# A change to a kernel

A Trainium2 kernel in raw Bass for eight cores. Each change is traced through the code before it is run; then its result is given, and at the end why.

## The inputs

From the reference program:

~~~python
D_MODEL = 1024
BATCH = 8
SEQ = 2048
DEPTH = 1
DEC_BATCH = 128
DEC_SEQ = 4
HG_HEADS = 4
HG_DK = 128
HG_DV = 128
HG_WIDTH = HG_HEADS * HG_DK
GDN_HEADS = 4
GDN_DK = 128
GDN_DV = 128
GDN_QK = GDN_HEADS * GDN_DK
GDN_V = GDN_HEADS * GDN_DV
CONV_W = 4
CONV_CH = 2 * GDN_QK + GDN_V
MEM_LEN = 256
MEM_HEADS = 4
MEM_HD = 128
MEM_WIDTH = MEM_HEADS * MEM_HD
N_BRANCH = 3
FF_RAW = -(-8 * D_MODEL // 3)
FFN_HIDDEN = -(-FF_RAW // 256) * 256
IN_WIDTH = 4 * HG_WIDTH + CONV_CH + GDN_V + 2 * GDN_HEADS + MEM_WIDTH + N_BRANCH * D_MODEL
CHUNK = 64
EPS = 1e-6
F32 = jnp.float32
def setup_inputs(seed: int = 0) -> dict:
    key = jax.random.key(seed)
    ks = iter(jax.random.split(key, 32))
    def nrm(shape, scale):
        return jax.random.normal(next(ks), shape, F32) * scale
    def gain(shape):
        return 1.0 + nrm(shape, 0.05)
    a_log = jnp.log(jax.random.uniform(next(ks), (DEPTH, GDN_HEADS), F32, 1.0, 16.0))
    dtv = jnp.exp(jax.random.uniform(next(ks), (DEPTH, GDN_HEADS), F32,
                                     math.log(1e-3), math.log(1e-1)))
    dt_bias = dtv + jnp.log(-jnp.expm1(-dtv))
    return {
        "x_prompt": nrm((BATCH, SEQ, D_MODEL), 1.0),
        "x_sample": nrm((DEC_BATCH, DEC_SEQ, D_MODEL), 1.0),
        "mem_prompt": nrm((BATCH, MEM_LEN, D_MODEL), 1.0),
        "cache_mem_k": nrm((DEPTH, DEC_BATCH, MEM_LEN, MEM_HEADS, MEM_HD), 1.0),
        "cache_mem_v": nrm((DEPTH, DEC_BATCH, MEM_LEN, MEM_HEADS, MEM_HD), 1.0),
        "state_hgrn": nrm((DEPTH, DEC_BATCH, HG_HEADS, HG_DK, HG_DV), 0.5),
        "state_gdn": nrm((DEPTH, DEC_BATCH, GDN_HEADS, GDN_DK, GDN_DV), 0.1),
        "state_gdn_conv": nrm((DEPTH, DEC_BATCH, CONV_W - 1, CONV_CH), 1.0),
        "hg_lb_logits": nrm((DEPTH + 1, HG_WIDTH), 0.5),
        "g_pre_mix": gain((DEPTH, D_MODEL)),
        "w_in": nrm((DEPTH, D_MODEL, IN_WIDTH), D_MODEL ** -0.5),
        "w_conv": nrm((DEPTH, CONV_W, CONV_CH), 0.5),
        "a_log": a_log,
        "dt_bias": dt_bias,
        "g_hg_out": gain((DEPTH, HG_WIDTH)),
        "g_gdn_out": gain((DEPTH, GDN_DV)),
        "g_mem": gain((DEPTH, D_MODEL)),
        "w_mem_kv": nrm((DEPTH, D_MODEL, 2 * MEM_WIDTH), D_MODEL ** -0.5),
        "w_br_hg": nrm((DEPTH, HG_WIDTH, D_MODEL), HG_WIDTH ** -0.5),
        "w_br_gdn": nrm((DEPTH, GDN_V, D_MODEL), GDN_V ** -0.5),
        "w_br_mem": nrm((DEPTH, MEM_WIDTH, D_MODEL), MEM_WIDTH ** -0.5),
        "w_out": nrm((DEPTH, D_MODEL, D_MODEL), D_MODEL ** -0.5),
        "g_post_mix": gain((DEPTH, D_MODEL)),
        "g_pre_ffn": gain((DEPTH, D_MODEL)),
        "w_ffn_in": nrm((DEPTH, D_MODEL, 2 * FFN_HIDDEN), D_MODEL ** -0.5),
        "w_ffn_out": nrm((DEPTH, FFN_HIDDEN, D_MODEL), FFN_HIDDEN ** -0.5),
        "g_post_ffn": gain((DEPTH, D_MODEL)),
    }
~~~

## The kernel

This version passes the check below. Parts that the changes do not touch are left out, as marked.

~~~python
import numpy as np
import ml_dtypes
import concourse.bass as bass
import concourse.mybir as mybir
from concourse.ap import AP
from concourse.bass_utils import run_bass_kernel_spmd
F32 = mybir.dt.float32
BF16 = mybir.dt.bfloat16
AF = mybir.ActivationFunctionType
ALU = mybir.AluOpType
NCORES = 8
D = 1024
SEQ = 2048
# ... lines 14 to 23 left out
SB_TOP = 229344
# ... lines 25 to 92 left out
class Eng:
# ... lines 94 to 101 left out
    def up(self, signal):
        stage = signal.split("_")[0] + "_" + self.name
        self.total[stage] = self.total.get(stage, 0) + 1
        if self.dry:
            sem, at = self.counts.setdefault(signal, (stage, []))
            assert sem == stage, signal
            at.append(self.total[stage])
        return self.sems[stage]
    def wait_ge(self, signal, val):
        if self.dry or val <= 0:
            return
        sem = signal
        if signal in self.counts:
            sem, at = self.counts[signal]
            val = at[val - 1]
        else:
            assert signal in self.sems or "ld" in signal or "st" in signal, signal
        if val > self.seen.get(sem, 0):
            self.h.wait_ge(self.sems[sem], val)
            self.seen[sem] = val
# ... lines 122 to 129 left out
class Mem:
    def __init__(self, nc, off):
        self.nc = nc
        self.off = off
        self.n = 0
    def __call__(self, name, shape, dtype):
        per = 2 if dtype == BF16 else 4
        for s in shape[1:]:
            per *= s
        off = (self.off + 31) // 32 * 32
        assert off + per <= SB_TOP, "SBUF overflow: %s (%d bytes at %d)" % (name, per, off)
        self.off = off + per
        return self.nc.alloc_sbuf_tensor_at(name, list(shape), dtype, offset=off)
def emit_program(counts, dry):
    nc = bass.Bass("TRN2", target_bir_lowering=False)
    S = Sems(nc)
# ... lines 146 to 163 left out
    w_out = din("w_out", [D, D])
    g_post_mix = din("g_post_mix", [D])
    w_ffn_in = din("w_ffn_in", [22, 128, 8, 2, 128])
# ... lines 167 to 187 left out
    sb = Mem(nc, SB_BASE)
    cst = sb("cst", [128, NCONST], BF16)
    vec = sb("vec", [128, NVEC], F32)
    rows = sb("rows", [128, 16], F32)
    OFF_W = 28000
    assert sb.off <= OFF_W, sb.off
# ... lines 194 to 239 left out
    def norm_sp(e, pre, bufs, tiles):
        for t, (src, rows, _) in enumerate(tiles):
            e.wait_ge(pre + "xs", t - 2)
            e.h.dma_start(out=bufs[0][t % 3][0:rows, :], in_=src).then_inc(S["%sld%d" % (pre, t % 3)], 16)
    def norm_act(e, pre, bufs, tiles):
# ... lines 245 to 247 left out
        for r in range(n + 1):
            if r >= 1:
# ... lines 250 to 259 left out
                e.h.activation(out=xs[t % 3][0:rows, :], in_=xb[t % 3][0:rows, :], func=AF.Copy,
# ... lines 261 to 266 left out
    def norm_pe(e, pre, bufs, tiles):
        e.wait_ge("ld_cst", 16)
        for t, (_, rows, _) in enumerate(tiles):
# ... lines 270 to 276 left out
    def norm_dve(e, pre, bufs, tiles, gname, dst):
        e.h.memset(bufs[3][:, :], 0.0).then_inc(e.up(pre + "st0"), 1)
        for t, (_, rows, tok0) in enumerate(tiles):
# ... lines 280 to 283 left out
    x_tiles = [(x_prompt[128 * t:128 * t + 128, :], 128, 128 * t) for t in range(16)] + [(x_sample[:, :], 64, SEQ)]
    m_tiles = [(mem_prompt[128 * t:128 * t + 128, :], 128, 128 * t) for t in range(2)]
    sb = Mem(nc, OFF_W)
    wgd = sb("wgd", [128, 8, 2056], BF16)
    whg = sb("whg", [128, 8, 2048], BF16)
    off_dead = sb.off
# ... lines 290 to 298 left out
    off_live = sb.off
# ... lines 300 to 353 left out
    ohs_2 = [sb("ohs%d" % i, [128, 512], BF16) for i in two]
    cvo = Mem(nc, off_dead + 48 * 256)("cvo", [64, 1536], F32)
    OFF_SMP = sb.off
# ... lines 357 to 367 left out
    OFF_SMP_END = sb.off
# ... lines 369 to 451 left out
    def loop_setup_pool(e):
        for i, (c0, c1) in enumerate(WG_COLS):
            e.h.dma_start(out=wgd[:, :, c0:c1], in_=w_in_v[:, :, 2048 + c0:2048 + c1]).then_inc(S["ld_wgd%d" % i], 16)
        for i, (c0, c1) in enumerate(WH_COLS):
# ... lines 456 to 561 left out
    def place_act(e, n, g):
# ... lines 563 to 570 left out
        if n == 16:
            h.activation(out=cx[:, 4 * g:4 * g + 4, :, 3:7],
                         in_=h4(b, 64).rearrange("p c (i t) -> p c i t", i=NS), func=AF.Copy).then_inc(e.up("a_cx"), 1)
        else:
            if n == 15:
                h.activation(out=ccv[:, 4 * g:4 * g + 4, :], in_=h4(b, 128)[:, :, 125:128],
                             func=AF.Copy).then_inc(e.up("a_ccv"), 1)
            h.activation(out=cext[:, 4 * g:4 * g + 4, 3:131], in_=h4(b, 128), func=AF.Copy).then_inc(e.up("a_cx"), 1)
# ... lines 579 to 581 left out
        for half in range(2):
# ... lines 583 to 686 left out
    def a_act(e, n):
# ... lines 688 to 694 left out
        if smp:
            for cb in range(3):
                e.wait_ge("a_pcv", cb + 1)
                h.activation(out=cvo[:, cb * 512:(cb + 1) * 512], in_=bank("cv%d" % cb, n)[0:64, :],
                             func=AF.Copy).then_inc(e.up("a_cvo"), 1)
# ... lines 700 to 705 left out
        h.activation(out=gcol[0:W, :], in_=bank("gt", n)[0:W, 0:12], func=AF.Copy).then_inc(e.up("a_gc"), 1)
# ... lines 707 to 932 left out
    def b_act(e, n):
# ... lines 934 to 939 left out
        h.activation(out=NT[0:T, :, 0:T], in_=PSB[3][0:T, 0:512].rearrange("p (h t) -> p h t", h=4)[:, :, 0:T],
                     func=AF.Copy).then_inc(e.up("b_NT"), 1)
        yield
        cur = 0
        for k in range(1, K):
            yield
            nxt = 1 - cur
            if k < K - 1:
                e.wait_ge("b_lt", 5 * n + k)
                h.activation(out=Tn[nxt][0:T, :, 0:T], in_=h4(PS[4 - k % 2], T, T), func=AF.Copy).then_inc(e.up("b_Tc"), 1)
            e.wait_ge("b_lp", 6 * n + k)
            h.activation(out=(PT_s if smp else PTb[nxt])[0:T, :, 0:T], in_=h4(PS[3 + k % 2], T, T), func=AF.Copy).then_inc(e.up("b_Pc"), 1)
# ... lines 952 to 954 left out
        h.activation(out=(nwT_s if smp else nwT)[:, :, 0:T], in_=h4(PS[7], T), func=AF.Copy,
# ... lines 956 to 960 left out
        h.activation(out=vnew[0:T, :, :], in_=h4(PS[7], 128, T), func=AF.Copy).then_inc(e.up("b_vn"), 1)
# ... lines 962 to 965 left out
        h.activation(out=gSbf[:, :, :], in_=gS32[:, :, :], func=AF.Copy).then_inc(e.up("b_Sbf"), 1)
# ... lines 967 to 1053 left out
    def p_act(e, n):
# ... lines 1055 to 1061 left out
        h.activation(out=of(hv_2, n)[0:W, :], in_=bank("hv", n)[0:W, :], func=AF.Copy).then_inc(e.up("p_v"), 1)
# ... lines 1063 to 1163 left out
        for half in range(2):
# ... lines 1165 to 1189 left out
    def k_act(e, n):
# ... lines 1191 to 1197 left out
        h.activation(out=(ktok_s if smp else ktok)[0:T, :, :], in_=PSB[BANK["hk", n]][0:T, 0:512].rearrange("p (h d) -> p h d", h=4),
                     func=AF.Copy).then_inc(e.up("k_ktok"), 1)
# ... lines 1200 to 1203 left out
        for b in range(2):
            e.wait_ge("k_S2", 2 * n + b + 1)
            h.activation(out=hSbf[:, :, :], in_=hS32[:, :, :], func=AF.Copy).then_inc(e.up("k_Sb"), 1)
# ... lines 1207 to 1293 left out
    wbr = Mem(nc, OFF_W)("wbr", [128, 3, 4, D], BF16)
    wq = Mem(nc, OFF_W + 24576)("wmq", [128, 8, 512], BF16)
    wg = [Mem(nc, 60896 + 6144 * fc if fc < 6 else 131552 + 6144 * (fc - 6))("wgate%d" % fc, [128, 8, 3, 128], BF16)
# ... lines 1297 to 1299 left out
    mrgT = Mem(nc, OFF_MRG)("mrgT", [128, 8, NTOK], BF16)
    sb = Mem(nc, OFF_MRG)
    memnT = sb("memnT", [128, 8, MEM], BF16)
    mxs = [sb("mxs%d" % i, [128, D], BF16) for i in range(2)]
    wkv = Mem(nc, 112128)("wkv", [128, 8, 1024], BF16)
    mnst = Mem(nc, 128512)("mnst", [128, 96], F32)
    sb = Mem(nc, 131552)
    m_bufs = ([sb("mxt%d" % i, [128, D], F32) for i in range(2)], mxs, mxs, mnst)
    OFF_STREAM = 143840
    sb = Mem(nc, OFF_STREAM)
# ... lines 1310 to 1314 left out
    OFF_ST = sb.off
    gS0 = sb("gS0", [128, 4, 4, 128], F32)
    hS0 = sb("hS0", [128, 4, 4, 128], F32)
    OFF_SB = sb.off
    S0bf = sb("S0bf", [128, 4, 4, 128], BF16)
    OFF_VM = sb.off
    gvnm = sb("gvnm", [64, 4, 512], BF16)
    hvm = sb("hvm", [64, 4, 512], BF16)
    Vc = Mem(nc, OFF_ST)("mVc", [128, 4, 2, 512], BF16)
    KcT = Mem(nc, OFF_ST + 8192)("mKcT", [128, 4, 4, 256], BF16)
    Kc = Mem(nc, OFF_SB)("mKc", [128, 4, 2, 512], BF16)
    kvo = Mem(nc, OFF_VM)("mkvo", [128, 2, 2, 512], F32)
    Pv = Mem(nc, OFF_VM + 4096)("mPv", [16, 4, 256], BF16)
    qz = Mem(nc, OFF_VM + 6144)("mqz", [128, 4, 16, 16], BF16)
# ... lines 1329 to 1341 left out
    OFF_VN = sb.off
    vnT = sb("vnT", [128, 4, 64], BF16)
    OFF_OS = sb.off
# ... lines 1345 to 1348 left out
    ogS = Mem(nc, OFF_VN)("ogS", [128, 256], BF16)
    ohS = Mem(nc, OFF_OS)("ohS", [128, 256], BF16)
    ETv = sb("mETv", [128, 4, 2, 16], BF16)
    omemS = sb("omemS", [128, 4, 64], BF16)
    assert sb.off <= OFF_SMP, (sb.off, OFF_SMP)
# ... lines 1354 to 1400 left out
    def kv_pool(e):
# ... lines 1402 to 1412 left out
        for b, wsrc in enumerate((w_br_hg, w_br_gdn, w_br_mem)):
# ... lines 1414 to 1437 left out
    def kv_act(e):
# ... lines 1439 to 1444 left out
        for hd in range(4):
            e.wait_ge("m_pk", hd + 1)
            h.activation(out=KT[:, hd, :], in_=PS[hd % 2][:, 0:MEM], func=AF.Copy).then_inc(e.up("m_kt"), 1)
        for mt in range(2):
            for kv in range(2):
                e.wait_ge("m_pkv", 2 * mt + kv + 1)
                h.activation(out=kvo[:, kv, mt, :], in_=PS[2 + kv][:, :], func=AF.Copy).then_inc(e.up("m_kvo"), 1)
# ... lines 1452 to 1546 left out
    def merge_out_act(e, i):
        t0, W = gw(i // 8)
        e.wait_ge("g_ad", 2 * i + 2)
        e.h.activation(out=mrgT[:, i % 8, t0:t0 + W], in_=acc[i % 2][:, 0:W], func=AF.Copy, scale=0.5).then_inc(e.up("g_mo"), 1)
# ... lines 1551 to 1640 left out
    def mem_act(e, g):
        h = e.h
        for heads in mem_steps(g):
            for hd, j, r in heads:
                if r == 0:
                    e.wait_ge("m_q", j + 1)
                    e.wait_ge("m_s", j - 1)
                    h.activation(out=mqT[j % 2][:, :], in_=mb("q", j)[:, 0:256], func=AF.Copy,
# ... lines 1649 to 1657 left out
                if r == 5:
                    e.wait_ge("m_tr", j + 1)
                    e.wait_ge("m_o", j - 1)
                    h.activation(out=ET[j % 2][:, :, :].rearrange("p c t -> p (c t)"), in_=mbb("t", j)[:, 0:512],
                                 func=AF.Copy).then_inc(e.up("m_ET"), 1)
# ... lines 1663 to 1706 left out
    def hst_act(e, u):
        h = e.h
        for r in range(10):
            if r < 2:
                e.wait_ge("ld_hs", 16 * (u + 1))
                e.wait_ge("bs_o", u)
                for ii in (2 * r, 2 * r + 1):
                    h.activation(out=S0bf[:, ii, :, :], in_=hS0[:, ii, :, :], func=AF.Copy).then_inc(e.up("ks_c"), 1)
            elif r < 4:
# ... lines 1716 to 1721 left out
                for ii in (2 * r - 4, 2 * r - 3):
                    i = 4 * u + ii
                    h.activation(out=hvm[0:64, ii, :], in_=hv_2[2][0:64, :], func=AF.Copy,
                                 scale=bmf[0:64, i:i + 1]).then_inc(e.up("ks_vm"), 1)
            elif r == 4:
                e.wait_ge("ks_o", u + 1)
                h.activation(out=oSh[:, :, 16 * u:16 * u + 16], in_=mb("ho", u)[:, 0:64].rearrange("p (h t) -> p h t", h=4),
                             func=AF.Copy).then_inc(e.up("ks_oc"), 1)
# ... lines 1730 to 1792 left out
    def gst_act(e, u):
# ... lines 1794 to 1796 left out
        for r in range(13):
            if r < 2:
                e.wait_ge("ld_gs", 16 * (u + 1))
                e.wait_ge("ks_o", u + 1)
                for ii in (2 * r, 2 * r + 1):
                    h.activation(out=S0bf[:, ii, :, :], in_=gS0[:, ii, :, :], func=AF.Copy).then_inc(e.up("bs_c"), 1)
            elif r == 3:
                e.wait_ge("bs_u", u + 1)
                e.wait_ge("m_z", 3)
                h.activation(out=vnT[:, :, 16 * u:16 * u + 16], in_=mb("gu", u)[:, 0:64].rearrange("p (h t) -> p h t", h=4),
                             func=AF.Copy).then_inc(e.up("bs_vt"), 1)
            elif 5 <= r < 7:
                e.wait_ge("bs_tr", u + 1)
                e.wait_ge("bs_S", 4 * u)
                for ii in (2 * r - 10, 2 * r - 9):
                    i = 4 * u + ii
                    h.activation(out=gvnm[0:64, ii, :], in_=mbb("gt", u)[0:64, 0:512], func=AF.Copy,
                                 scale=bmf[0:64, i:i + 1]).then_inc(e.up("bs_vm"), 1)
            elif r == 8:
                e.wait_ge("bs_o", u + 1)
                h.activation(out=oSg[:, :, 16 * u:16 * u + 16], in_=mb("go", u)[:, 0:64].rearrange("p (h t) -> p h t", h=4),
                             func=AF.Copy).then_inc(e.up("bs_oc"), 1)
# ... lines 1819 to 1835 left out
        for r in range(13):
            if 1 <= r < 5:
                i = 4 * u + r - 1
                e.wait_ge("bs_c", i + 1)
                h.tensor_tensor(out=gS0[:, r - 1, :, :], in0=gS0[:, r - 1, :, :],
                                in1=AP(eGbc_s, 4 * i + 3, [[256, 128], [64, 4], [0, 128]]),
                                op=ALU.mult).then_inc(e.up("bs_m"), 1)
            yield
    def nrm_pe(e):
        h = e.h
        b = muse(e, "qs", 0)
        e.wait_ge("ld_xns", 16)
        for hd in range(4):
            for k in range(8):
                ins = h.matmul(b[:, hd * 64:hd * 64 + 64], lhsT=wq[:, k, hd * 128:(hd + 1) * 128], rhs=xnS[:, k, :],
                               start=(k == 0), stop=(k == 7))
        ins.then_inc(e.up("v_q"), 1)
        yield
        b = muse(e, "gn", 0)
        e.wait_ge("n_sg", 1)
        h.matmul(b[:, 0:256], lhsT=ones, rhs=sqS[:, :], start=True, stop=False)
        h.matmul(b[:, 0:256], lhsT=ones, rhs=sqq_2[2][:, :], start=False, stop=True).then_inc(e.up("n_mg"), 1)
        yield
        b = muse(e, "hn", 0)
        e.wait_ge("n_sh", 1)
        h.matmul(b[:, 0:256], lhsT=ones, rhs=sqS[:, :]).then_inc(e.up("n_mh"), 1)
        yield
    def nrm_act(e):
        h = e.h
        flat = lambda t: t[:, :, :].rearrange("p h t -> p (h t)")
        e.wait_ge("v_q", 1)
        e.wait_ge("v_z", 1)
        for ii in range(4):
            h.activation(out=AP(qz, ii * 20, [[1024, 128], [256, 4], [64, 4], [1, 4]]),
                         in_=mb("qs", 0)[:, 0:256].rearrange("p (h q t) -> p h q t", h=4, q=4)[:, :, :, 4 * ii:4 * ii + 4],
                         func=AF.Copy, scale=-SC).then_inc(e.up("v_qz"), 1)
        e.wait_ge("bs_oc", 4)
        h.activation(out=sqS[:, :], in_=flat(oSg), func=AF.Square, scale=1.0 / OSC).then_inc(e.up("n_sg"), 1)
        yield
        e.wait_ge("n_mg", 1)
        h.activation(out=sqS[:, :], in_=flat(oSh), func=AF.Square).then_inc(e.up("n_sh"), 1)
        h.activation(out=lnvS[:, :], in_=mb("gn", 0)[:, 0:256], func=AF.Ln, scale=OSC * OSC / 128,
                     bias=512.0 * EPS * EPS).then_inc(e.up("n_lg"), 1)
        e.wait_ge("n_lg", 1)
        h.activation(out=lnvS[:, :], in_=lnvS[:, :], func=AF.Exp, scale=-0.5).then_inc(e.up("n_eg"), 1)
        e.wait_ge("n_mh", 1)
        e.wait_ge("n_og", 1)
        h.activation(out=lnvS[:, :], in_=mb("hn", 0)[:, 0:256], func=AF.Ln, scale=1.0 / 128, bias=EPS).then_inc(e.up("n_lh"), 1)
        e.wait_ge("n_lh", 1)
        h.activation(out=lnvS[:, :], in_=lnvS[:, :], func=AF.Exp, scale=-0.5).then_inc(e.up("n_eh"), 1)
        yield
        yield
    def nrm_dve(e):
        h = e.h
        flat = lambda t: t[:, :, :].rearrange("p h t -> p (h t)")
        yield
        e.wait_ge("n_eg", 1)
        h.tensor_tensor(out=lnvS[:, :], in0=flat(oSg), in1=lnvS[:, :], op=ALU.mult).then_inc(e.up("n_g1"), 1)
        e.wait_ge("n_g1", 1)
        h.scalar_tensor_tensor(out=ogS[:, :], in0=lnvS[:, :], scalar=vc("gghalf"), in1=flat(zsg_2[2]),
                               op0=ALU.mult, op1=ALU.mult).then_inc(e.up("n_og"), 1)
        yield
        e.wait_ge("n_eh", 1)
        h.tensor_tensor(out=lnvS[:, :], in0=flat(oSh), in1=lnvS[:, :], op=ALU.mult).then_inc(e.up("n_h1"), 1)
        e.wait_ge("n_h1", 1)
        h.tensor_tensor(out=ohS[:, :], in0=lnvS[:, :], in1=thg_2[2][:, :], op=ALU.mult).then_inc(e.up("n_oh"), 1)
        yield
    def cache_pool(e, u):
        h = e.h
        def load_k(u):
            h.dma_start(out=Kc[:, :, :, :], in_=ck_v[:, 4 * u:4 * u + 4, :, :]).then_inc(S["ld_kc"], 16)
        if u == 0:
            e.wait_ge("ks_u", 16)
            h.memset(qz[:, :, :, :], 0.0).then_inc(e.up("v_z"), 1)
            e.wait_ge("bs_S", 16)
            load_k(0)
            e.wait_ge("st_gs", 64)
        e.wait_ge("v_o", u)
        h.dma_start(out=Vc[:, :, :, :], in_=cv_v[:, 4 * u:4 * u + 4, :, :]).then_inc(S["ld_vc"], 16)
        for s in range(22):
# ... lines 1916 to 1921 stand in the diff
        for s in range(22):
            if 8 <= s < 12:
                i = 4 * u + s - 8
                muse(e, "kt", i)
                e.wait_ge("ld_kc", 16 * (u + 1))
                for hd in range(4):
                    for c in range(2):
                        ins = h.transpose(out=mbb("kt", i)[:, hd * 256 + c * 128:hd * 256 + c * 128 + 128],
                                          in_=Kc[:, s - 8, c, hd * 128:(hd + 1) * 128], identity=ident)
                ins.then_inc(e.up("v_tr"), 1)
            if s == 13:
                e.wait_ge("v_kc", 4 * u + 4)
                e.wait_ge("v_qz", 4)
                for p in range(2):
                    b = muse(e, "sc%d" % p, u)
                    for hl in range(2):
                        hd = 2 * p + hl
                        for ii in range(4):
                            ins = h.matmul(b[0:16, hl * 256:(hl + 1) * 256], lhsT=qz[:, hd, 4 * u + ii, :],
                                           rhs=KcT[:, ii, hd, :], start=(ii == 0), stop=(ii == 3))
                    ins.then_inc(e.up("v_s"), 1)
            if s == 17:
                muse(e, "pt", u)
                e.wait_ge("v_P", u + 1)
                for hd in range(4):
                    for c in range(2):
                        ins = h.transpose(out=mbb("pt", u)[:, hd * 32 + c * 16:hd * 32 + c * 16 + 16],
                                          in_=Pv[0:16, hd, c * 128:(c + 1) * 128], identity=C("ident", 16, 16))
                ins.then_inc(e.up("v_pt"), 1)
            if s == 20:
                b = muse(e, "vo", u)
                e.wait_ge("ld_vc", 16 * (u + 1))
                e.wait_ge("v_ET", u + 1)
                for hd in range(4):
                    for ii in range(4):
                        for c in range(2):
                            ins = h.matmul(b[:, hd * 16 + 4 * ii:hd * 16 + 4 * ii + 4], lhsT=Vc[:, ii, c, hd * 128:(hd + 1) * 128],
                                           rhs=ETv[:, hd, c, 4 * ii:4 * ii + 4], start=(c == 0), stop=(c == 1))
                ins.then_inc(e.up("v_o"), 1)
            yield
    def cache_act(e, u):
        h = e.h
        for s in range(22):
            if 9 <= s < 13:
                i = 4 * u + s - 9
                e.wait_ge("v_tr", i + 1)
                e.wait_ge("v_s", 2 * u)
                if u == 0:
                    e.wait_ge("st_hs", 64)
                h.activation(out=KcT[:, s - 9, :, :].rearrange("p h m -> p (h m)"), in_=mbb("kt", i)[:, 0:1024],
                             func=AF.Copy).then_inc(e.up("v_kc"), 1)
            if s == 15:
                e.wait_ge("v_mn", 2 * u + 2)
                e.wait_ge("v_pt", u)
                e.wait_ge("m_z", 2)
                for hd in range(4):
                    c0 = 4 * u + hd
                    h.activation(out=Pv[0:16, hd, :], in_=mb("sc%d" % (hd // 2), u)[0:16, (hd % 2) * 256:(hd % 2) * 256 + 256],
                                 func=AF.Exp, scale=-1.0, bias=sden[0:16, 16 + c0:17 + c0],
                                 accum_out=sden[0:16, c0:c0 + 1]).then_inc(e.up("v_ex"), 1)
            if s == 18:
                e.wait_ge("v_pt", u + 1)
                e.wait_ge("v_o", u)
                h.activation(out=ETv[:, :, :, :].rearrange("p h c t -> p (h c t)"), in_=mbb("pt", u)[:, 0:128],
                             func=AF.Copy).then_inc(e.up("v_ET"), 1)
            yield
    def cache_dve(e, u):
        h = e.h
        for s in range(22):
            if s == 14:
                for p in range(2):
                    c0 = 16 + 4 * u + 2 * p
                    e.wait_ge("v_s", 2 * u + p + 1)
                    e.wait_ge("m_z", 2)
                    h.tensor_reduce(out=sden[0:16, c0:c0 + 2], in_=mb("sc%d" % p, u)[0:16, :].rearrange("p (c m) -> p c m", c=2),
                                    axis=mybir.AxisListType.X, op=ALU.min).then_inc(e.up("v_mn"), 1)
            if s == 16:
                e.wait_ge("v_ex", 4 * u + 4)
                h.reciprocal(out=sden[0:16, 32 + 4 * u:36 + 4 * u], in_=sden[0:16, 4 * u:4 * u + 4]).then_inc(e.up("v_rc"), 1)
                e.wait_ge("v_rc", u + 1)
                h.tensor_tensor(out=Pv[0:16, :, :], in0=Pv[0:16, :, :], in1=bc_free(sden[0:16, 32 + 4 * u:36 + 4 * u], 256),
                                op=ALU.mult).then_inc(e.up("v_P"), 1)
            if s == 21:
                e.wait_ge("v_o", u + 1)
                h.tensor_copy(out=omemS[:, :, 16 * u:16 * u + 16],
                              in_=mb("vo", u)[:, 0:64].rearrange("p (h t) -> p h t", h=4)).then_inc(e.up("v_om"), 1)
            yield
    def nothing(e, *_):
        return
        yield
    def groups(e, merge, mem, hst, gst, nrm, cache):
        weave(mem(e, 0))
        for g in range(9):
            parts = [merge(e, g)]
            if g < 7:
                parts.append(mem(e, g + 1))
            if g < 4:
                parts.append(hst(e, g))
                parts.append(gst(e, g))
            elif g < 8:
                if g == 4:
                    parts.append(nrm(e))
                parts.append(cache(e, g - 4))
            weave(*parts[1:], parts[0])
    OFF_H = OFF_W
    OFF_H_END = OFF_H + 17 * 4096
    assert OFF_H_END <= OFF_MRG
    OFF_HNT = SB_TOP - 33792
# ... lines 2030 to 2036 stand in the diff
    ojk = sb("ojk", [128, D], BF16)
    ojunk = sb("ojunk", [128, 512], BF16)
    ohs = [sb("ohs%d" % i, [128, D], BF16) for i in range(2)]
    ostat = sb("ostat", [128, 100], F32)
    assert sb.off <= OFF_ST
    def merge_done(e):
        e.wait_ge("g_mo", 72)
# ... lines 2044 to 2060 stand in the diff
        for t, (src, rows, _) in enumerate(x_tiles):
            e.wait_ge("o_h", t - 1)
            e.h.dma_start(out=oxt[t % 2][0:rows, :], in_=src).then_inc(S["ld_ox%d" % (t % 2)], 16)
            if t >= 2:
                e.h.dma_start(out=h_d[128 * t - 256:128 * t - 128, :], in_=hall[:, t - 2, :]).then_inc(S["st_h"], 16)
        e.wait_ge("o_h", 17)
        e.h.dma_start(out=h_d[15 * 128:16 * 128, :], in_=hall[:, 15, :]).then_inc(S["st_h"], 16)
        e.h.dma_start(out=h_d[16 * 128:16 * 128 + 64, :], in_=hall[0:64, 16, :]).then_inc(S["st_h"], 16)
    def out_pe(e):
        h = e.h
        merge_done(e)
        e.wait_ge("ld_wo", 128)
        for r in range(19):
            if r < 17:
                _, rows, tok0 = x_tiles[r]
                for half in range(2):
                    i = 2 * r + half
# ... lines 2078 to 2084 stand in the diff
                rows = x_tiles[t][1]
                e.wait_ge("o_hs", t + 1)
                e.wait_ge("o_hn", t - 1)
                for k in range(8):
                    ins = h.transpose(out=PSB[4 + t % 2][:, k * 128:k * 128 + rows],
                                      in_=ohs[t % 2][0:rows, k * 128:(k + 1) * 128], identity=C("ident", rows, rows))
                ins.then_inc(e.up("o_tr"), 1)
    def out_act(e):
        h = e.h
        merge_done(e)
        e.wait_ge("o_st0", 1)
        for r in range(18):
            if r < 17:
                rows = x_tiles[r][1]
                for half in range(2):
                    i = 2 * r + half
                    e.wait_ge("o_pm", i + 1)
                    e.wait_ge("o_sq", i)
                    h.activation(out=ojunk[0:rows, :], in_=PS[i % 4][0:rows, :], func=AF.Square,
                                 accum_out=ostat[0:rows, i:i + 1]).then_inc(e.up("o_sq"), 1)
                e.wait_ge("o_sum", r + 1)
                h.activation(out=ostat[0:rows, 40 + r:41 + r], in_=ostat[0:rows, 40 + r:41 + r], func=AF.Ln,
                             scale=1.0 / D, bias=EPS).then_inc(e.up("o_r1"), 1)
                e.wait_ge("o_r1", r + 1)
                h.activation(out=ostat[0:rows, 40 + r:41 + r], in_=ostat[0:rows, 40 + r:41 + r], func=AF.Exp,
                             scale=-0.5).then_inc(e.up("o_rs"), 1)
            if r >= 1:
                t = r - 1
                rows = x_tiles[t][1]
                e.wait_ge("o_h", t + 1)
                h.activation(out=ojk[0:rows, :], in_=hall[0:rows, t, :], func=AF.Square,
                             accum_out=ostat[0:rows, 60 + t:61 + t]).then_inc(e.up("o_s2"), 1)
                e.wait_ge("o_s2", t + 1)
                h.activation(out=ostat[0:rows, 80 + t:81 + t], in_=ostat[0:rows, 60 + t:61 + t], func=AF.Ln,
                             scale=1.0 / D, bias=EPS).then_inc(e.up("o_r2"), 1)
# ... lines 2120 to 2135 stand in the diff
                h.tensor_tensor(out=ostat[0:rows, 40 + r:41 + r], in0=ostat[0:rows, 2 * r:2 * r + 1],
                                in1=ostat[0:rows, 2 * r + 1:2 * r + 2], op=ALU.add).then_inc(e.up("o_sum"), 1)
                e.wait_ge("o_rs", r + 1)
                for half in range(2):
                    h.scalar_tensor_tensor(out=hall[0:rows, r, half * 512:(half + 1) * 512],
                                           in0=PS[(2 * r + half) % 4][0:rows, :], scalar=ostat[0:rows, 40 + r:41 + r],
                                           in1=gpm[0:rows, half * 512:(half + 1) * 512], op0=ALU.mult,
                                           op1=ALU.mult).then_inc(e.up("o_gm"), 1)
            if r >= 2:
                t = r - 2
                _, rows, tok0 = x_tiles[t]
                e.wait_ge("o_tr", t + 1)
                src = PSB[4 + t % 2][:, 0:1024].rearrange("p (k t) -> p k t", k=8)[:, :, 0:rows]
                h.tensor_tensor(out=hnT[:, :, tok0:tok0 + rows], in0=src, in1=bc_free(vc("g_pre_ffn", 0, 8), rows),
                                op=ALU.mult).then_inc(e.up("o_hn"), 1)
    TGS = [(0, 512), (512, 512), (1024, 512), (1536, 512), (2048, 64)]
# ... lines 2152 to 2167 stand in the diff
        e.wait_ge("st_h", 16 * 17)
# ... lines 2169 to 2175 stand in the diff
            h.dma_start(out=wfo[:, j, :], in_=w_ffn_out[128 * j:128 * j + 128, :]).then_inc(S["ld_wfo"], 16)
        for t in range(17):
            rows = x_tiles[t][1]
            e.wait_ge("f_yg", 2 * t + 2)
            e.wait_ge("ld_hx%d" % (t % 2), 16 * (t // 2 + 1))
            h.tensor_tensor(out=fyt[t % 2][0:rows, :], in0=fyt[t % 2][0:rows, :], in1=fhx[t % 2][0:rows, :],
                            op=ALU.add).then_inc(e.up("f_y"), 1)
    def ffn_sp(e):
        out_done(e)
        e.h.dma_start(out=gpf[:, :], in_=g_post_ffn.partition_broadcast(128)).then_inc(S["ld_gpf"], 16)
        for t in range(2):
            e.h.dma_start(out=fhx[t][:, :], in_=h_d[128 * t:128 * t + 128, :]).then_inc(S["ld_hx%d" % t], 16)
        for t in range(17):
            e.wait_ge("f_y", t + 1)
            dst = y_prompt[128 * t:128 * t + 128, :] if t < 16 else y_sample[:, :]
            e.h.dma_start(out=dst, in_=fyt[t % 2][0:x_tiles[t][1], :]).then_inc(S["st_y%d" % (t % 2)], 16)
            if t + 2 < 17:
                rows = x_tiles[t + 2][1]
                e.h.dma_start(out=fhx[t % 2][0:rows, :],
                              in_=h_d[128 * (t + 2):128 * (t + 2) + rows, :]).then_inc(S["ld_hx%d" % (t % 2)], 16)
        e.wait_ge("st_y0", 16 * 9)
        e.wait_ge("st_y1", 16 * 8)
    def ffn_pe(e):
        h = e.h
        out_done(e)
        i = 0
        for j in range(22):
            wb = wfi[j % 3]
            e.wait_ge("ld_wfi%d" % (j % 3), 16 * (j // 3 + 1))
            for (s0, W) in TGS:
                par = i % 2
                e.wait_ge("f_s2", i - 1)
                for k in range(8):
                    ins = h.matmul(PS[2 * par][:, 0:W], lhsT=wb[:, k, 0, :], rhs=hnT[:, k, s0:s0 + W],
                                   start=(k == 0), stop=(k == 7))
                ins.then_inc(e.up("f_g"), 1)
                e.wait_ge("f_a", i - 1)
                for k in range(8):
                    ins = h.matmul(PS[2 * par + 1][:, 0:W], lhsT=wb[:, k, 1, :], rhs=hnT[:, k, s0:s0 + W],
                                   start=(k == 0), stop=(k == 7))
                ins.then_inc(e.up("f_u"), 1)
                i += 1
        e.wait_ge("ld_wfo", 16 * 22)
        for t in range(17):
            rows = x_tiles[t][1]
            if t == 16:
                e.wait_ge("f_a", i)
            else:
                e.wait_ge("f_a", i - 4 + t // 4)
            for half in range(2):
                e.wait_ge("f_yg", 2 * (t - 2) + half + 1)
                for j in range(22):
                    ins = h.matmul(PS[4 + 2 * (t % 2) + half][0:rows, :], lhsT=actT[:, j, 128 * t:128 * t + rows],
                                   rhs=wfo[:, j, half * 512:(half + 1) * 512], start=(j == 0), stop=(j == 21))
                ins.then_inc(e.up("f_o"), 1)
    def ffn_act(e):
        h = e.h
        out_done(e)
        i = 0
        for j in range(22):
            for (s0, W) in TGS:
                e.wait_ge("f_g", i + 1)
                e.wait_ge("f_s2", i)
                h.activation(out=fth[:, 0:W], in_=PS[2 * (i % 2)][:, 0:W], func=AF.Tanh, scale=0.5).then_inc(e.up("f_th"), 1)
                i += 1
        for t in range(17):
            rows = x_tiles[t][1]
            e.wait_ge("f_st0", t + 1)
            for half in range(2):
                e.wait_ge("f_o", 2 * t + half + 1)
                e.wait_ge("f_sq", 2 * t + half)
                h.activation(out=fjunk[0:rows, :], in_=PS[4 + 2 * (t % 2) + half][0:rows, :], func=AF.Square,
                             accum_out=fstat[0:rows, half:half + 1]).then_inc(e.up("f_sq"), 1)
            e.wait_ge("f_sum", t + 1)
            h.activation(out=fstat[0:rows, 3:4], in_=fstat[0:rows, 2:3], func=AF.Ln, scale=1.0 / D,
                         bias=EPS).then_inc(e.up("f_ln"), 1)
            e.wait_ge("f_ln", t + 1)
            h.activation(out=fstat[0:rows, 3:4], in_=fstat[0:rows, 3:4], func=AF.Exp, scale=-0.5).then_inc(e.up("f_rs"), 1)
    def ffn_dve(e):
        h = e.h
        out_done(e)
        i = 0
        for j in range(22):
            for (s0, W) in TGS:
                par = i % 2
                e.wait_ge("f_th", i + 1)
                e.wait_ge("f_a", i)
                h.scalar_tensor_tensor(out=s2[:, 0:W], in0=fth[:, 0:W], scalar=1.0, in1=PS[2 * par][:, 0:W],
                                       op0=ALU.add, op1=ALU.mult).then_inc(e.up("f_s2"), 1)
                e.wait_ge("f_u", i + 1)
                e.wait_ge("f_s2", i + 1)
                h.scalar_tensor_tensor(out=actT[:, j, s0:s0 + W], in0=s2[:, 0:W], scalar=0.5, in1=PS[2 * par + 1][:, 0:W],
                                       op0=ALU.mult, op1=ALU.mult).then_inc(e.up("f_a"), 1)
                i += 1
        e.wait_ge("ld_gpf", 16)
        for t in range(17):
            rows = x_tiles[t][1]
            e.wait_ge("f_yg", 2 * t)
            e.wait_ge("f_rs", t)
            h.memset(fstat[:, :], 0.0).then_inc(e.up("f_st0"), 1)
            e.wait_ge("f_sq", 2 * t + 2)
            h.tensor_tensor(out=fstat[0:rows, 2:3], in0=fstat[0:rows, 0:1], in1=fstat[0:rows, 1:2],
                            op=ALU.add).then_inc(e.up("f_sum"), 1)
            e.wait_ge("f_rs", t + 1)
            if t >= 2:
                e.wait_ge("st_y%d" % (t % 2), 16 * (t // 2))
            for half in range(2):
                h.scalar_tensor_tensor(out=fyt[t % 2][0:rows, half * 512:(half + 1) * 512],
                                       in0=PS[4 + 2 * (t % 2) + half][0:rows, :], scalar=fstat[0:rows, 3:4],
                                       in1=gpf[0:rows, half * 512:(half + 1) * 512], op0=ALU.mult,
                                       op1=ALU.mult).then_inc(e.up("f_yg"), 1)
    with nc.Block() as block_:
        @block_.tensor
        def _(h):
            e = Eng(h, "pe", S, counts, dry)
            loop_setup_pe(e)
            loop(e, a_pe, b_pe, p_pe, k_pe)
            kv_pe(e)
            groups(e, merge_pe, mem_pe, hst_pe, gst_pe, nrm_pe, cache_pe)
            out_pe(e)
            ffn_pe(e)
        @block_.scalar
        def _(h):
            e = Eng(h, "act", S, counts, dry)
            setup_act(e)
            loop_setup_act(e)
            loop(e, a_act, b_act, p_act, k_act)
            kv_act(e)
            groups(e, merge_act, mem_act, hst_act, gst_act, nrm_act, cache_act)
            out_act(e)
            ffn_act(e)
        @block_.vector
        def _(h):
            e = Eng(h, "dve", S, counts, dry)
            loop_setup_dve(e)
            loop(e, a_dve, b_dve, p_dve, k_dve)
            kv_dve(e)
            groups(e, merge_dve, mem_dve, hst_dve, gst_dve, nrm_dve, cache_dve)
            out_dve(e)
            ffn_dve(e)
        @block_.gpsimd
        def _(h):
            e = Eng(h, "pool", S, counts, dry)
            loop_setup_pool(e)
# ... lines 2320 to 2326 stand in the diff
        def _(h):
            e = Eng(h, "sp", S, counts, dry)
            setup_sp(e)
            loop_setup_sp(e)
            loop_sp(e)
            mg_sp(e)
            out_sp(e)
            ffn_sp(e)
    return nc
def build_program():
    counts = {}
    emit_program(counts, True)
    return emit_program(counts, False)
_PROG = []
def _get_prog():
    if not _PROG:
        _PROG.append(build_program())
    return _PROG[0]
def pack_vecs(inputs):
    v = np.zeros((128, NVEC_IN), np.float32)
    def put(name, a):
        a = np.asarray(a, dtype=np.float32)
        v[0:a.shape[1], VC[name]:VC[name] + a.shape[0]] = a.T
    put("g_pre_mix", inputs["g_pre_mix"][0].reshape(8, 128))
    put("g_mem", inputs["g_mem"][0].reshape(8, 128))
    put("g_hg", inputs["g_hg_out"][0].reshape(4, 128))
    put("g_gdn", inputs["g_gdn_out"][0].reshape(1, 128))
    put("l0", inputs["hg_lb_logits"][0].reshape(4, 128))
    put("l1", inputs["hg_lb_logits"][1].reshape(4, 128))
    put("g_pre_ffn", inputs["g_pre_ffn"][0].reshape(8, 128))
    put("w_conv", inputs["w_conv"][0].reshape(48, 128))
    return v
def pack_ffn_in(w):
    return w.reshape(8, 128, 2, 22, 128).transpose(3, 1, 0, 2, 4)
def pack_gate(w):
    return w[:, 4616:7688].reshape(8, 128, 3, 8, 128).transpose(3, 1, 0, 2, 4)
def kernel(**inputs):
    nc = _get_prog()
    f = lambda a: np.ascontiguousarray(np.asarray(a, dtype=np.float32))
    inputs = {k: np.asarray(v) for k, v in inputs.items()}
    vecs = pack_vecs(inputs)
    w_ffn_in = f(pack_ffn_in(inputs["w_ffn_in"][0]))
    w_gate = f(pack_gate(inputs["w_in"][0]))
    rows = np.zeros(16, np.float32)
    rows[0:4] = inputs["dt_bias"][0]
    rows[8:12] = inputs["a_log"][0]
    in_maps = []
    for c in range(NCORES):
        sl = slice(NS * c, NS * c + NS)
        m = {
            "x_prompt": f(inputs["x_prompt"][c]),
            "x_sample": f(inputs["x_sample"][sl]).reshape(NS * TS, D),
            "mem_prompt": f(inputs["mem_prompt"][c]),
            "cache_mem_k": f(inputs["cache_mem_k"][0, sl]).reshape(NS, MEM, 512),
            "cache_mem_v": f(inputs["cache_mem_v"][0, sl]).reshape(NS, MEM, 512),
            "state_hgrn": f(inputs["state_hgrn"][0, sl]),
            "state_gdn": f(inputs["state_gdn"][0, sl]),
            "state_gdn_conv": f(inputs["state_gdn_conv"][0, sl]),
            "vecs": vecs,
            "w_in": f(inputs["w_in"][0]),
            "w_mem_kv": f(inputs["w_mem_kv"][0]),
            "w_br_hg": f(inputs["w_br_hg"][0]),
            "w_br_gdn": f(inputs["w_br_gdn"][0]),
            "w_br_mem": f(inputs["w_br_mem"][0]),
            "w_out": f(inputs["w_out"][0]),
            "g_post_mix": f(inputs["g_post_mix"][0]),
            "w_ffn_in": w_ffn_in,
            "w_gate": w_gate,
            "w_ffn_out": f(inputs["w_ffn_out"][0]),
            "g_post_ffn": f(inputs["g_post_ffn"][0]),
            "consts": CONST_ARR,
            "rows": rows,
        }
        in_maps.append(m)
    res = run_bass_kernel_spmd(nc, in_maps, core_ids=list(range(NCORES)))
    R = res.results
    yp = np.stack([R[c]["y_prompt"] for c in range(NCORES)], 0)
    ys = np.concatenate([R[c]["y_sample"].reshape(NS, TS, D) for c in range(NCORES)], 0)
    mk = np.stack([R[c]["new_mem_k"].reshape(MEM, 4, 128) for c in range(NCORES)], 0)[None]
    mv = np.stack([R[c]["new_mem_v"].reshape(MEM, 4, 128) for c in range(NCORES)], 0)[None]
# ... lines 2407 to 2413 left out
~~~

## The check

Each version is built for the chip and then run in the instruction-level simulator with its race detector on. The run must end, and the outputs must be finite and agree with the reference within bounds. A version can fail by a data race, a semaphore race, a deadlock, NaN or inf, wrong values, a read of memory that it has not written, or a refusal by the build. The simulator fills memory that was never written with NaN and refuses most reads of bytes that still belong to an earlier tile.

## Change 1, to the kernel above

~~~diff
--- before.py
+++ after.py
@@ -1916,6 +1916,11 @@
             if s == 13 and u < 3:
                 e.wait_ge("v_tr", 4 * u + 4)
                 load_k(u + 1)
+            if s == 14 and u == 3:
+                e.wait_ge("v_tr", 16)
+                e.wait_ge("v_s", 8)
+                for k in range(8):
+                    h.dma_start(out=wo_2[k // 4][:, k % 4, :], in_=w_out[128 * k:128 * k + 128, :]).then_inc(S["ld_wo"], 16)
             yield
     def cache_pe(e, u):
         h = e.h
@@ -2030,7 +2035,7 @@
     h_d = nc.dram_tensor("h_spill", [17 * 128, D], F32).ap()
     hall = Mem(nc, OFF_H)("hall", [128, 17, D], F32)
     hnT = Mem(nc, OFF_HNT)("hnT", [128, 8, NTOK], BF16)
-    wo = Mem(nc, OFF_ST)("wo", [128, 8, D], BF16)
+    wo_2 = [Mem(nc, OFF_ST + 8192)("wo0", [128, 4, D], BF16), Mem(nc, OFF_SB)("wo1", [128, 4, D], BF16)]
     sb = Mem(nc, OFF_STREAM)
     gpm = sb("gpm", [128, D], F32)
     oxt = [sb("oxt%d" % i, [128, D], F32) for i in range(2)]
@@ -2044,17 +2049,14 @@
     def out_pool(e):
         h = e.h
         merge_done(e)
+        for j in range(2):
+            h.dma_start(out=wfi[j][:, :, :, :], in_=w_ffn_in[j]).then_inc(S["ld_wfi%d" % j], 16)
         for t in range(17):
             rows = x_tiles[t][1]
             e.wait_ge("o_gm", 2 * t + 2)
             e.wait_ge("ld_ox%d" % (t % 2), 16 * (t // 2 + 1))
             h.tensor_tensor(out=hall[0:rows, t, :], in0=hall[0:rows, t, :], in1=oxt[t % 2][0:rows, :],
                             op=ALU.add).then_inc(e.up("o_h"), 1)
-    def out_load_pool(e):
-        e.wait_ge("v_o", 4)
-        e.wait_ge("v_s", 8)
-        for k in range(8):
-            e.h.dma_start(out=wo[:, k, :], in_=w_out.rearrange("(k p) c -> p k c", p=128)[:, k, :]).then_inc(S["ld_wo"], 16)
     def out_sp(e):
         merge_done(e)
         e.h.dma_start(out=gpm[:, :], in_=g_post_mix.partition_broadcast(128)).then_inc(S["ld_gpm"], 16)
@@ -2078,7 +2080,7 @@
                     e.wait_ge("o_gm", i - 3)
                     for k in range(8):
                         ins = h.matmul(PS[i % 4][0:rows, :], lhsT=mrgT[:, k, tok0:tok0 + rows],
-                                       rhs=wo[:, k, half * 512:(half + 1) * 512], start=(k == 0), stop=(k == 7))
+                                       rhs=wo_2[k // 4][:, k % 4, half * 512:(half + 1) * 512], start=(k == 0), stop=(k == 7))
                     ins.then_inc(e.up("o_pm"), 1)
             if r >= 2:
                 t = r - 2
@@ -2120,16 +2122,19 @@
                 e.wait_ge("o_r2", t + 1)
                 h.activation(out=ostat[0:rows, 80 + t:81 + t], in_=ostat[0:rows, 80 + t:81 + t], func=AF.Exp,
                              scale=-0.5).then_inc(e.up("o_rt"), 1)
-                e.wait_ge("o_rt", t + 1)
-                e.wait_ge("o_tr", t - 1)
-                h.activation(out=ohs[t % 2][0:rows, :], in_=hall[0:rows, t, :], func=AF.Copy,
-                             scale=ostat[0:rows, 80 + t:81 + t]).then_inc(e.up("o_hs"), 1)
     def out_dve(e):
         h = e.h
         merge_done(e)
         h.memset(ostat[:, :], 0.0).then_inc(e.up("o_st0"), 1)
         e.wait_ge("ld_gpm", 16)
         for r in range(19):
+            if 1 <= r < 18:
+                t = r - 1
+                rows = x_tiles[t][1]
+                e.wait_ge("o_rt", t + 1)
+                e.wait_ge("o_tr", t - 1)
+                h.tensor_scalar(out=ohs[t % 2][0:rows, :], in0=hall[0:rows, t, :], scalar1=ostat[0:rows, 80 + t:81 + t],
+                                scalar2=None, op0=ALU.mult).then_inc(e.up("o_hs"), 1)
             if r < 17:
                 rows = x_tiles[r][1]
                 e.wait_ge("o_sq", 2 * r + 2)
@@ -2152,16 +2157,17 @@
     sb = Mem(nc, OFF_H)
     wfo = sb("wfo", [128, 22, D], BF16)
     actT = sb("actT", [128, 22, NTOK], BF16)
-    wfi = [sb("wfi%d" % i, [128, 8, 2, 128], BF16) for i in range(3)]
-    s2 = sb("fs2", [128, 512], F32)
+    wfi = [Mem(nc, off)("wfi%d" % i, [128, 8, 2, 128], BF16) for i, off in enumerate((166016, 190432, 170112))]
+    sb = Mem(nc, 174208)
     gpf = sb("gpf", [128, D], F32)
     fth = sb("fth", [128, 512], F32)
     fyt = [sb("fyt%d" % i, [128, D], F32) for i in range(2)]
-    assert sb.off <= OFF_HNT
+    assert sb.off <= 190432
     sb = Mem(nc, SB_BASE)
     fhx = [sb("fhx%d" % i, [128, D], F32) for i in range(2)]
     fjunk = sb("fjunk", [128, 512], BF16)
     fstat = sb("fstat", [128, 8], F32)
+    s2 = sb("fs2", [128, 512], F32)
     assert sb.off <= OFF_H
     def out_done(e):
         e.wait_ge("o_hn", 17)
@@ -2169,7 +2175,7 @@
     def ffn_pool(e):
         h = e.h
         out_done(e)
-        for j in range(22):
+        for j in range(2, 22):
             e.wait_ge("f_u", 5 * (j - 2))
             h.dma_start(out=wfi[j % 3][:, :, :, :], in_=w_ffn_in[j]).then_inc(S["ld_wfi%d" % (j % 3)], 16)
         for j in range(22):
@@ -2320,7 +2326,6 @@
             loop(e, a_pool, none, p_pool, none)
             kv_pool(e)
             groups(e, merge_pool, nothing, hst_pool, gst_pool, nothing, cache_pool)
-            out_load_pool(e)
             out_pool(e)
             ffn_pool(e)
         @block_.sync
~~~

### Trace

1. Hunks in order.
   - `cache_pool`: at `s == 14 and u == 3`, waits on `v_tr` 16 and `v_s` 8, then eight DMAs of `w_out` into `wo_2`, `ld_wo` += 16 each.
   - `wo` (16384 bytes at OFF_ST) becomes `wo0` at OFF_ST+8192 and `wo1` at OFF_SB, 8192 bytes each.
   - `out_pool`: loads `wfi[0]` and `wfi[1]` right after `merge_done`. `out_load_pool`, with its waits `v_o` 4 and `v_s` 8, is removed, as is its call.
   - `out_pe`: rhs becomes `wo_2[k // 4][:, k % 4, ...]`.
   - `out_act`: the `ohs` copy leaves, with its waits `o_rt` t+1 and `o_tr` t-1. `out_dve` gains it as a `tensor_scalar` at the head of iteration r, with t = r-1.
   - FFN layout: `wfi` at 166016, 190432 and 170112; `gpf`, `fth`, `fyt` from 174208; `s2` moves to the SB_BASE area.
   - `ffn_pool`: its load loop starts at j = 2.

2. `wo_2` placement. `gS0` and `hS0` are 4·4·128·4 = 8192 bytes each, so OFF_SB = OFF_ST+16384. `KcT` is 4·4·256·2 = 8192 bytes at OFF_ST+8192, exactly `wo0`. `Kc` is 8192 bytes at OFF_SB, exactly `wo1`. Can the DMAs overwrite live cache data? The last reads of `Kc` are the transposes ending in `v_tr` 16; the last reads of `KcT` are the score matmuls ending in `v_s` 8. Both are waited on directly before the loads. `Vc` at OFF_ST is no longer covered by `wo`, so `v_o` is not needed for it. `out_pe` waits `ld_wo` 128 = 8·16, the full count. The float32-to-bf16 cast is issued from GpSimd, where the Trainium skill's DMA page places casting DMAs. These bytes are in order.

3. Pool blocking at s = 14. PE posts `v_s` 8 at s = 13 of u = 3, after `v_kc` 16 from ACT's s = 12. The pool's position is later than all of them in the cache strand. Whether a merge step on PE needs a later pool step depends on `weave` and `merge_pool`, which are left out.

4. Early `wfi` loads. `merge_done` is `e.wait_ge("g_mo", 72)`. The last eight `g_mo` belong to group 8, woven after cache u = 3 on every engine that calls `groups`. PE's group-8 matmuls follow its `v_o` 4 matmuls, and matmuls complete in program order per the Trainium skill's TensorE page. DVE also waits `v_o` 4 in `cache_dve` before group 8. The exact waits inside merge are not printed, but nothing printed puts a `Vc`, `Pv` or `qz` read after group 8.
   Bytes: the out-stage buffers take 4096+8192+2048+1024+4096+400 = 19856 from 143840, ending at 163696, asserted ≤ OFF_ST. `wfi[0]` is 166016–170112 and `wfi[1]` is 190432–194528. They miss `wo0`/`wo1` when OFF_ST lies in 161920–165856. OFF_ST itself comes from lines left out, so this stays unproved.

5. FFN layout in bytes. `wfo` is 28000–73056 and `actT` adds 22·2112·2 = 92928, ending at 165984. `wfi[0]` ends at 170112 and `wfi[2]` at 174208. `gpf` ends at 178304, `fth` at 180352, `fyt` at 188544, which is ≤ 190432. `wfi[1]` ends at 194528, below OFF_HNT = 229344-33792 = 195552. Nothing overlaps. `s2` ends at SB_BASE+8192+1024+32+2048 = SB_BASE+11296, which must be ≤ 28000; SB_BASE is not printed. `s2` is first written after `out_done`, when the constants in the SB_BASE area have no printed reader left.

6. `wfi` counts. j = 0 and 1 give `ld_wfi0` and `ld_wfi1` 16 each. j = 2 waits `f_u` 0; j = 3 waits `f_u` 5, when PE has finished the five groups of j = 0. The counts match PE's `16 * (j // 3 + 1)`.

7. The moved `ohs` operation. Operands are legal: float32 SBUF input, a `[rows, 1]` float32 scalar, bf16 SBUF output. `o_tr` t-1 guards the reuse of `ohs[t % 2]`. Does its new place in DVE's order fit ACT's order? ACT's iteration r first does, for r < 17, two squares and `e.wait_ge("o_sum", r + 1)`, then `o_r1` and `o_rs`; only afterwards, for r ≥ 1, come `o_h`, `o_s2`, `o_r2` and `o_rt` for t = r-1. DVE's iteration r now begins with `e.wait_ge("o_rt", t + 1)`, that is `o_rt` r, and only afterwards posts `o_sum` r+1.

8. First trips by hand. `up` folds signals into `o_act` and `o_dve`.
   - r = 0, ACT: `o_sq` brings `o_act` to 1 and 2, then ACT waits for `o_sum` 1.
   - r = 0, DVE: `o_st0` makes `o_dve` 1; there is no `ohs` block; `o_sum` makes it 2. ACT posts `o_r1` (3) and `o_rs` (4). DVE posts two `o_gm`, so `o_dve` = 4. Pool adds and posts `o_h` 1.
   - r = 1, ACT: after `o_pm` 3 and 4, `o_sq` brings `o_act` to 5 and 6. ACT then waits `o_sum` 2. In DVE's program order `o_hs` 1 is value 5 and `o_sum` 2 is value 6, so ACT waits for `o_dve` ≥ 6.
   - r = 1, DVE: it waits `o_rt` 1. In ACT's order `o_r1` is 7, `o_rs` 8, `o_s2` 9, `o_r2` 10 and `o_rt` 11, so DVE waits for `o_act` ≥ 11.
   `o_act` stands at 6 and `o_dve` at 4, and each engine's next increment lies behind its own wait.

9. Could another engine break the cycle? Only ACT raises `o_act` and only DVE raises `o_dve`, and each takes its instructions in order. In the old order the `o_rt` wait stood on ACT itself, after `o_sum`, so DVE never needed `o_rt` before posting `o_sum`. A middle trip, r = 8, has the same shape: `o_sum` 9 behind `o_rt` 8 on DVE, `o_rt` 8 behind `o_sum` 9 on ACT. Only r = 17 lacks it, because `r < 17` skips ACT's `o_sum` wait; execution never gets there. PE at r = 2 stops on `o_hs` 1, and every engine's `out_done` then waits for `o_hn`.

10. Ranking. The ACT–DVE cycle at r = 1 of the out stage is met on every schedule. OFF_ST, SB_BASE and the weave rest on lines left out and show no printed fault. The forecast is that the kernel stops there, with ACT on `o_sum` 2 and DVE on `o_rt` 1.

Verdict before the run: it deadlocks (chance of passing: 2 in 100).

### Result

The version deadlocked.

~~~text
DeadlockException: Deadlock detected!
simulate(): machine quiescent with 5 timeline(s) still parked — deadlock:
  Core 0: DVE waits for ACT, ACT waits for DVE.
  Core 0: DVE is stuck at I-23608 (EventSemaphore, just before kernel.py:2136): o_act (Sem198) is 6 and must be >= 11. ACT I-19933 (Activation, kernel.py:2108) would add 1, but comes 1 instruction after I-19932, where ACT is stuck; 112 more instructions would add to it.
  Core 0: ACT is stuck at I-19932 (EventSemaphore, just before kernel.py:2108): o_dve (Sem173) is 4 and must be >= 6. DVE I-23609 (TensorScalarPtr, kernel.py:2136) would add 1, but comes 1 instruction after I-23608, where DVE is stuck; 81 more instructions would add to it.
  Core 0: PL is stuck at I-25616 (EventSemaphore, just before kernel.py:2058): o_dve (Sem173) is 4 and must be >= 8. DVE I-23609 (TensorScalarPtr, kernel.py:2136) would add 1, but comes 1 instruction after I-23608, where DVE is stuck; 81 more instructions would add to it.
  Core 0: PE is stuck at I-13795 (EventSemaphore, just before kernel.py:2091): o_dve (Sem173) is 4 and must be >= 5. DVE I-23609 (TensorScalarPtr, kernel.py:2136) would add 1, but comes 1 instruction after I-23608, where DVE is stuck; 81 more instructions would add to it.
  Core 0: SP is stuck at I-26012 (EventSemaphore, just before kernel.py:2065): o_pool (Sem199) is 1 and must be >= 2. PL I-25618 (TensorTensor, kernel.py:2058) would add 1, but comes 2 instructions after I-25616, where PL is stuck; 15 more instructions would add to it.
~~~

## Trying a fix

Steps 7 to 9 found this: DVE's wait for `o_act` 11 is `o_rt` 1, and ACT's wait for `o_dve` 6 is `o_sum` 2. PE, Pool and SP only follow. The moved block must stand after `o_sum` in its iteration; here it goes after `o_gm` too, still on DVE.

~~~diff
--- before.py
+++ after.py
@@ -2129,11 +2129,4 @@
         e.wait_ge("ld_gpm", 16)
         for r in range(19):
-            if 1 <= r < 18:
-                t = r - 1
-                rows = x_tiles[t][1]
-                e.wait_ge("o_rt", t + 1)
-                e.wait_ge("o_tr", t - 1)
-                h.tensor_scalar(out=ohs[t % 2][0:rows, :], in0=hall[0:rows, t, :], scalar1=ostat[0:rows, 80 + t:81 + t],
-                                scalar2=None, op0=ALU.mult).then_inc(e.up("o_hs"), 1)
             if r < 17:
                 rows = x_tiles[r][1]
@@ -2147,4 +2140,11 @@
                                            in1=gpm[0:rows, half * 512:(half + 1) * 512], op0=ALU.mult,
                                            op1=ALU.mult).then_inc(e.up("o_gm"), 1)
+            if 1 <= r < 18:
+                t = r - 1
+                rows = x_tiles[t][1]
+                e.wait_ge("o_rt", t + 1)
+                e.wait_ge("o_tr", t - 1)
+                h.tensor_scalar(out=ohs[t % 2][0:rows, :], in0=hall[0:rows, t, :], scalar1=ostat[0:rows, 80 + t:81 + t],
+                                scalar2=None, op0=ALU.mult).then_inc(e.up("o_hs"), 1)
             if r >= 2:
                 t = r - 2
~~~

At r = 1 `o_sum` 2 becomes `o_dve` 5, posted before DVE waits for `o_rt` 1, so ACT proceeds. PE's `o_tr` r-1 needs `o_hs` r-1 and `o_gm` 2r-2, both from earlier DVE iterations, so no new cycle appears. The main risk is a race that the deadlock hid: the early `wfi` loads or the new FFN layout, whose bases rest on left-out lines. The printed byte totals fit, so a pass is likely. Chance of passing: 88 in 100.

The patched version passed the check.

The run confirms that with the block behind `o_gm` both engines get through the out stage, and that the race the forecast feared did not show in the simulator; the patched version was not run on a chip. The patch cures the fault and keeps every part of the change. It puts `o_hn` for t = r-2 behind the `o_rt` r wait. By the printed waits the end of DVE's body, after `o_hn`, would also serve. The early `wfi` loads were not tested alone.

## Why change 1 failed

The rule comes from in-order issue: a wait holds back every increment that stands after it in the engine's program order, so what it waits for must not need one of them. In the kernel before the change the `o_rt` wait stood on ACT, after ACT's own `o_rt` increment. By the code's wait order a chip would hang too; the Trainium skill's page on hangs lists unsatisfiable semaphore waits as a cause (not run).

The trace in hindsight. The forecast was right, by the real cause. Steps 7 and 8 decided it. Step 9 has two false statements. "Only r = 17 lacks it": r = 0 and r = 18 lack it too, because they have no `ohs` block. "every engine's `out_done` then waits for `o_hn`": no engine gets there, as each is stopped inside the out stage. Steps 3, 4 and 5 rested on left-out lines for the weave, OFF_ST and SB_BASE. The patched version keeps those placements and loads, so its pass settles these doubts for the simulator only. No second fault showed.

To carry over. When an operation moves to another in-order engine, list what its waited signal needs from that engine, and check that those increments come earlier in the new program order; trace the first iteration in which both waits are live.
